# A change to a kernel

A Trainium2 kernel in raw Bass. Each change is traced through the code before it is run; then its result is given, and at the end why.

## The inputs

From the reference program:

~~~python
D_MODEL = 1024
BATCH = 1
SEQ = 256
DEPTH = 2
CHUNK = 64
N_A_LAYERS = max(1, DEPTH // 2)
N_B_LAYERS = DEPTH - N_A_LAYERS
N_HEADS = 16
HEAD_DIM = D_MODEL // N_HEADS
Q_BLOCK = 128
CONV_K = 31
N_EXPERTS = 16
N_GROUPS = 4
EXPERTS_PER_GROUP = N_EXPERTS // N_GROUPS
TOP_K = 2
D_EXPERT = D_MODEL
MOE_BLOCK = 256
ALPHA = (2.0 * DEPTH) ** 0.25
BETA = (8.0 * DEPTH) ** -0.25
LN_EPS = 1e-5
kernel_name = "yoco_conformer_fox_grouped_moe_deepnorm"
_drawn_inputs = setup_inputs
def setup_inputs(seed: int = 0) -> dict:
    key = jax.random.key(seed)
    ks = jax.random.split(key, 32)
    D, H, F, E = D_MODEL, N_HEADS, D_EXPERT, N_EXPERTS
    f32 = jnp.float32
    def nrm(i, shape, scale):
        return jax.random.normal(ks[i], shape, f32) * scale
    w_kvf = jnp.concatenate([
        nrm(20, (D, D), D ** -0.5),
        nrm(21, (D, D), BETA * D ** -0.5),
        nrm(22, (D, H), 0.1 * D ** -0.5)], axis=1)
    return {
        "x": nrm(0, (BATCH, SEQ, D), 1.0),
        "c": nrm(1, (BATCH, D), 1.0),
        "w_ada": nrm(2, (DEPTH, D, 6 * D), 0.1 * D ** -0.5),
        "b_ada": nrm(3, (DEPTH, 6 * D), 0.01),
        "ln_mix_g": 1.0 + nrm(4, (DEPTH, D), 0.02),
        "ln_mix_b": nrm(5, (DEPTH, D), 0.02),
        "ln_ffn_g": 1.0 + nrm(6, (DEPTH, D), 0.02),
        "ln_ffn_b": nrm(7, (DEPTH, D), 0.02),
        "w_pw1": nrm(8, (N_A_LAYERS, D, 2 * D), D ** -0.5),
        "b_pw1": nrm(9, (N_A_LAYERS, 2 * D), 0.01),
        "w_dw": nrm(10, (N_A_LAYERS, CONV_K, 1, D), CONV_K ** -0.5),
        "b_dw": nrm(11, (N_A_LAYERS, D), 0.01),
        "conv_ln_g": 1.0 + nrm(12, (N_A_LAYERS, D), 0.02),
        "conv_ln_b": nrm(13, (N_A_LAYERS, D), 0.02),
        "w_pw2": nrm(14, (N_A_LAYERS, D, D), BETA * D ** -0.5),
        "b_pw2": nrm(15, (N_A_LAYERS, D), 0.01),
        "w_ada_kv": nrm(16, (D, 2 * D), 0.1 * D ** -0.5),
        "b_ada_kv": nrm(17, (2 * D,), 0.01),
        "w_kvf": w_kvf,
        "b_f": 1.0 + 4.0 * jax.random.uniform(ks[23], (H,), f32),
        "w_q": nrm(24, (N_B_LAYERS, D, D), D ** -0.5),
        "w_o": nrm(25, (N_B_LAYERS, D, D), BETA * D ** -0.5),
        "router_w": nrm(26, (D, E), D ** -0.5),
        "router_b": nrm(27, (E,), 0.01),
        "w_gate": nrm(28, (DEPTH, E, D, F), D ** -0.5),
        "w_up": nrm(29, (DEPTH, E, D, F), D ** -0.5),
        "w_down": nrm(30, (DEPTH, E, F, D), BETA * F ** -0.5),
    }
def setup_inputs(seed=0):
    import zlib
    import numpy as np
    out = dict(_drawn_inputs(seed))
    spreads = {}
    factors = {'b_pw1': 3.617, 'conv_ln_g': 3.615, 'b_ada_kv': 4.046}
    for name, (base, spread) in spreads.items():
        noise = np.random.default_rng([zlib.crc32(name.encode()), seed]).standard_normal(out[name].shape)
        drawn = base * np.exp(spread * noise) if base else spread * noise
        out[name] = __import__('jax').numpy.asarray(drawn.astype(out[name].dtype))
    for name, factor in factors.items():
        out[name] = (out[name] * factor).astype(out[name].dtype)
    return out
~~~

## The kernel

This version passes the check below. Parts that the changes do not touch are left out, as marked.

~~~python
import collections
import math
from contextlib import ExitStack
import concourse.bass as bass
from concourse import mybir
F32 = mybir.dt.float32
I32 = mybir.dt.int32
ALU = mybir.AluOpType
ACT = mybir.ActivationFunctionType
AX = mybir.AxisListType
P = 128
# ... lines 12 to 17 stand in the diff
def trunk_kernel(nc, x, c, w_ada, b_ada, ln_mix_g, ln_mix_b, ln_ffn_g, ln_ffn_b,
                 w_pw1, b_pw1, w_dw, b_dw, conv_ln_g, conv_ln_b, w_pw2, b_pw2,
                 w_ada_kv, b_ada_kv, w_kvf, b_f, w_q, w_o,
                 router_w, router_b, w_gate, w_up, w_down, out):
    DEPTH, E, D, F = w_gate.shape
    SEQ = x.shape[1]
# ... lines 24 to 27 left out
    TT = SEQ // P
    KD = D // P
    KH = KD // 2
    HALF = D // 2
    PAD = TAPS - 1
# ... lines 33 to 38 stand in the diff
    FOURS = (TAPS + 3) // 4
    SHIFTED = SEQ + 4 * (FOURS - 1)
    ADA_G = 4
# ... lines 42 to 48 left out
    L_MOE0 = L_ADA1_G0 + ADA_G
# ... lines 50 to 54 left out
    L_WO = L_ADA1_G2 + ADA_G
    L_MOE1 = L_WO + 2
    LOADS = L_MOE1 + 6 * E
    EXTRA = 1
    home, earlier, visit, opens = [], [], [], {}
    waiting, last_in, visits = collections.deque(range(RING)), {}, collections.Counter()
    for i in range(LOADS):
# ... lines 62 to 66 left out
        if l is None:
            waiting = collections.deque(s for s in waiting if s < RING)
        s = waiting.popleft()
        waiting.append(s)
        home.append(s)
        earlier.append(None if i in opens else last_in.get(s))
        last_in[s] = i
        visits[s] += 1
        visit.append(visits[s])
    def halves(w):
        return w.rearrange("(h k p) f -> h p k f", h=2, p=P)
    def long_halves(w):
        return w.rearrange("(h p k) f -> h p k f", h=2, p=P)
    wide_ada = [[w_ada[l, :, g * 2048:(g + 1) * 2048].rearrange("(p j k) f -> j p k f", j=ADA_G, k=2)
# ... lines 81 to 87 left out
    wq_h = long_halves(w_q[0])
# ... lines 89 to 95 stand in the diff
            return ctx.enter_context(nc.sbuf_tensor(name, shape, dt))
        def sem(name):
            return ctx.enter_context(nc.semaphore(name))
        def slot(index):
            return ring[:, home[index], :] if home[index] < RING else spare
        ring = sb("ring", [P, RING, KH * D])
        xs = sb("xs", [P, TT, D])
        hs = sb("hs", [P, TT, D])
# ... lines 104 to 115 left out
        ident = sb("ident", [P, P])
        before = sb("before", [P, P])
        upto = sb("upto", [P, P])
# ... lines 119 to 125 stand in the diff
        eps = sb("eps", [P, 1])
# ... lines 127 to 133 left out
        r_sel = sb("r_sel", [P, TT, E])
        r_gs = sb("r_gs", [P, TT, GROUPS])
# ... lines 136 to 160 stand in the diff
        U = part(KD * (SEQ + PAD + 1), to="p (k t) -> p k t", k=KD)
        CV = part(KD * SEQ, to="p (k t) -> p k t", k=KD)
        colrows = part(D)
        brow = part(D)
        SG = part(2 * SEQ, to="p (b t) -> p b t", b=2)
        crstd = part(SEQ)
        taps4 = CV[:, KD - 1, :].rearrange("p (g k m) -> p g k m", g=4, k=KD)
        at[0] = 0
# ... lines 169 to 175 left out
        hflat = hs[:, :, :].rearrange("p t d -> p (t d)")
        PR = hflat[:, 0:1152].rearrange("p (b n) -> p b n", b=3)
        PRT = hflat[:, 1152:1920].rearrange("p (b n) -> p b n", b=2)
        at[0] = 3 * KD * SEQ
# ... lines 180 to 194 stand in the diff
        colrows_in = sem("colrows_in")
        c_in = sem("c_in")
        mods_zeroed = sem("mods_zeroed")
# ... lines 198 to 241 left out
        pos_done = sem("pos_done")
        routed = sem("routed")
        G_built = sem("G_built")
        GW_built = sem("GW_built")
        X_summed = sem("X_summed")
# ... lines 247 to 253 stand in the diff
        hh_turned = sem("hh_turned")
# ... lines 255 to 261 stand in the diff
        k_copied = sem("k_copied")
# ... lines 263 to 293 left out
            return tile[:, (n % SHIFTS) * SHIFTED:(n % SHIFTS + 1) * SHIFTED]
# ... lines 295 to 306 stand in the diff
            def load(index, source):
                if index in opens:
                    sp.wait_ge(logits_done, opens[index] + 1)
                elif earlier[index] is not None:
                    sp.wait_ge(half_free, earlier[index] + 1)
                where = slot(index)
# ... lines 313 to 319 stand in the diff
                    load(index + j, w[j])
            def load_pair(index, w):
                for h in range(2):
                    load(index + h, w[h])
# ... lines 324 to 328 left out
            sp.dma_start(cact[:, :], c.rearrange("o (p k) -> (o p) k", p=P)).then_inc(c_in, 16)
# ... lines 330 to 345 left out
        def _(pool):
# ... lines 347 to 349 left out
            pool.memset(ident[:, :], 0.0).then_inc(consts, 1)
            pool.memset(before[:, :], 1.0).then_inc(consts, 1)
            pool.memset(upto[:, :], 1.0).then_inc(consts, 1)
            pool.memset(cmask[:, :], 0.0).then_inc(consts, 1)
            pool.memset(ones[:, :], 1.0).then_inc(consts, 1)
# ... lines 355 to 366 stand in the diff
                               pattern=[[1, P]], channel_multiplier=-1).then_inc(consts, 1)
            pool.affine_select(out=upto[:, :], in_=upto[:, :], compare_op=ALU.is_ge, fill=0.0, base=0,
# ... lines 369 to 375 stand in the diff
            pool.memset(plus1[64:P, 1:2], 0.0).then_inc(consts, 1)
            pool.wait_ge(consts, CONSTS - 4)
            for s in range(4):
                pool.tensor_copy(lane[32 * s:32 * s + 32, :], ident[32 * s:32 * s + 32, 32 * s:32 * s + 32]).then_inc(consts, 1)
            pool.wait_ge(consts, CONSTS)
# ... lines 381 to 383 left out
            pool.dma_start(rbias[:, :], router_b.rearrange("(o e) -> o e", o=1).to_broadcast([P, E])).then_inc(router_in, 16)
# ... lines 385 to 390 left out
            for i, f in enumerate(CONV_PE):
                if i >= 2:
                    pool.wait_ge(shift_used, 4 * (i - 1))
                for q in range(4):
# ... lines 395 to 403 stand in the diff
                for q in range(4):
                    src = w.rearrange("(g q n) -> q g n", g=n, q=4)[q:q + 1]
                    act.dma_start(tile[32 * q:32 * q + 1, :, :], src).then_inc(signal, 16)
# ... lines 407 to 410 left out
            for r, w in ((0, w_dw[0, :, 0, :]), (ROW_BA, b_pw1.rearrange("o (r d) -> (o r) d", r=2)), (ROW_BDW, b_dw),
                         (ROW_LNG, conv_ln_g), (ROW_LNB, conv_ln_b)):
                act.dma_start(colrows[r:r + w.shape[0], :], w).then_inc(colrows_in, 16)
            act.wait_ge(c_in, 16)
            act.activation(cact[:, :], cact[:, :], ACT.Silu).then_inc(c_acted, 1)
# ... lines 416 to 421 left out
            def copy_hT():
                for b in (0, 2):
                    act.wait_ge(h_turned, 4 * turned[0] + b + 1)
                    act.activation(hT[:, 2 * b:2 * b + 2, :], PS[:, b, :].rearrange("p (k t) -> p k t", k=2),
                                   ACT.Copy).then_inc(hT_copied, 1)
                turned[0] += 1
            norms = [0]
            def layer_norm_root():
                l, of_moe = divmod(norms[0] // TT, 2)
                if of_moe:
                    act.wait_ge(sums_done, STRIPS * (l + 1))
                else:
# ... lines 434 to 440 stand in the diff
                for t in range(TT):
# ... lines 442 to 444 left out
            def moe(l):
# ... lines 446 to 491 stand in the diff
            for f in range(KD):
# ... lines 493 to 497 left out
            def take_shifted(n):
# ... lines 499 to 501 left out
                act.activation(shifted(n), PS[:, 1 + n % 3, 0:SHIFTED], ACT.Copy).then_inc(shift_copied, 1)
# ... lines 503 to 513 left out
            for k in range(KD):
                act.wait_ge(cen_ready, k + 1)
                act.activation(hflat[:, k * SEQ:(k + 1) * SEQ], CV[:, k, :], ACT.Square).then_inc(sq_ready, 1)
# ... lines 517 to 564 left out
        def _(pe):
# ... lines 566 to 642 left out
            def project_T(index, banks, done):
                for h in range(2):
# ... lines 645 to 654 left out
                    if h == 0:
                        last.then_inc(half_free, 1)
# ... lines 657 to 666 left out
            def moe(index, l):
# ... lines 668 to 681 left out
                pe.wait_ge(sel_ready, l + 1)
# ... lines 683 to 832 stand in the diff
            pe.wait_ge(c_spread, 1)
# ... lines 834 to 855 left out
            for f in range(KD):
                for g in range(2):
                    for j in range(4):
                        if f == g == 0:
                            arrived(L_PW1 + j)
                        for kk in range(2):
# ... lines 862 to 865 left out
                            if f == KD - 1 and g == 1 and kk == 1 and j < 3:
                                last.then_inc(half_free, 1)
# ... lines 868 to 1013 left out
        def _(dve):
            chain = [0]
            def link(ins):
                chain[0] += 1
                ins.then_inc(dchain, 1)
                dve.wait_ge(dchain, chain[0])
# ... lines 1020 to 1098 left out
            def moe(l):
# ... lines 1100 to 1103 left out
                dve.tensor_tensor(r_ex[:, :, :], r_p[:, :, :], r_s[:, :].unsqueeze(2).to_broadcast([P, TT, E]),
                                  ALU.subtract).then_inc(lmax_ready, 1)
# ... lines 1106 to 1119 left out
                link(dve.tensor_scalar(r_gs[:, :, :], r_gr[:, :, :], 1.0, None, ALU.is_lt))
                gb = r_gs[:, :, :].rearrange("p t g -> p (t g)").unsqueeze(2).to_broadcast([P, 2 * GROUPS, PER])
                dve.tensor_tensor(selg, selg, gb, ALU.mult).then_inc(sel_ready, 1)
                link(dve.tensor_tensor(wg, wg, gb, ALU.mult))
# ... lines 1124 to 1203 stand in the diff
            link(dve.memset(U[:, :, PAD + SEQ:PAD + SEQ + 1], 0.0))
            dve.wait_ge(consts, CONSTS)
            dve.wait_ge(c_acted, 1)
            dve.tensor_copy(crep[:, :, :], cact[:, :].unsqueeze(2).to_broadcast([P, KD, 32])).then_inc(c_spread, 1)
# ... lines 1208 to 1221 left out
            for step, f, *taps in DVE_STEPS:
                if step == "u":
                    dve.wait_ge(sig_ready, f + 1)
                    dve.scalar_tensor_tensor(out=U[:, f, PAD:PAD + SEQ], in0=PS[:, f, 0:SEQ],
                                             scalar=colv[:, f, ROW_BA:ROW_BA + 1], in1=SG[:, f % 2, :],
                                             op0=ALU.add, op1=ALU.mult).then_inc(u_ready, 1)
                    continue
                first, count = taps
                first = (first,) if isinstance(first, int) else first
                for i in range(count):
                    for fc, j0 in zip(f, first):
                        j = j0 + i
                        if j == 0:
                            dve.wait_ge(u_ready, fc + 1)
                            ins = dve.tensor_scalar(CV[:, fc, :], U[:, fc, 0:SEQ], colv[:, fc, 0:1],
                                                    colv[:, fc, ROW_BDW:ROW_BDW + 1], ALU.mult, ALU.add)
                        else:
                            dve.wait_ge(dchain, tap_done[fc])
                            ins = dve.scalar_tensor_tensor(out=CV[:, fc, :], in0=U[:, fc, j:j + SEQ],
# ... lines 1241 to 1320 left out
def kernel(**inputs):
# ... lines 1322 to 1331 left out
    shape = arrays["in_x_dram"].shape
# ... lines 1333 to 1336 left out
~~~

## The check

Each version is built for the chip and then run in the instruction-level simulator with its race detector on. The run must end, and the outputs must be finite and agree with the reference within bounds. A version can fail by a data race, a semaphore race, a deadlock, NaN or inf, wrong values, a read of memory that it has not written, or a refusal by the build. The simulator fills memory that was never written with NaN and refuses most reads of bytes that still belong to an earlier tile.

## Change 1, to the kernel above

~~~diff
--- before.py
+++ after.py
@@ -12,6 +12,7 @@
 BANK = 512
 SLOTS = 32
 STRIPS = 4
+MOST_BLOCKS = 32
 RING = 8
 MASKED = -1e30
 LN_EPS = 1e-5
@@ -33,6 +34,7 @@
     ALPHA = (2.0 * DEPTH) ** 0.25
     assert (D, F, TT, HD, E, DEPTH) == (1024, 1024, 2, 64, GROUPS * PER, 2)
     QUART = D // STRIPS
+    NC = QUART // P
     assert HALF == BANK and SLOTS * STRIPS == P
     ROW_BA, ROW_BB, ROW_BDW, ROW_LNG, ROW_LNB = range(TAPS, TAPS + 5)
     NROWS = TAPS + 5
@@ -89,7 +91,7 @@
     wo_h = halves(w_o[0])
     gate_h = w_gate.rearrange("l e (h p k) f -> (l e) h p k f", h=2, p=P)
     up_h = w_up.rearrange("l e (h p k) f -> (l e) h p k f", h=2, p=P)
-    down_h = w_down.rearrange("l e (h q p c) f -> (l e) h p q c f", h=2, q=2, c=2)
+    down_h = w_down.rearrange("l e (h q p c) f -> (l e) h p q c f", h=2, p=P, c=NC)
     ctx = ExitStack()
     with ctx:
         def sb(name, shape, dt=F32):
@@ -119,7 +121,9 @@
         ones = sb("ones", [P, P])
         ones_d = sb("ones_d", [P, P])
         lane = sb("lane", [P, 32])
-        slot1 = sb("slot1", [P, SEQ + SLOTS])
+        slots = sb("slots", [P, SLOTS])
+        limits = sb("limits", [P, SEQ // SLOTS])
+        ahead = sb("ahead", [P, E, E])
         cmask = sb("cmask", [P, P])
         plus1 = sb("plus1", [P, 3])
         later = sb("later", [P, 2 * GROUPS, PER])
@@ -136,25 +140,31 @@
         r_gc = sb("r_gc", [P, TT, GROUPS])
         r_gr = sb("r_gr", [P, TT, GROUPS])
         r_w = sb("r_w", [P, TT, E])
-        r_pos = sb("r_pos", [P, TT, E + 1])
-        r_wn = sb("r_wn", [P, TT, E + 1])
+        r_pos = sb("r_pos", [P, TT, E])
+        r_wn = sb("r_wn", [P, TT, E])
         r_s = sb("r_s", [P, TT])
-        r_over = sb("r_over", [1, E, SEQ // SLOTS])
-        r_n = sb("r_n", [1, E])
-        blocks_i = sb("blocks_i", [1, E], I32)
+        r_n = sb("r_n", [P, E])
+        r_start = sb("r_start", [P, E])
+        r_all = sb("r_all", [P, 1])
+        place = [sb(f"place{i}", [P, TT]) for i in range(2)]
+        share = [sb(f"share{i}", [P, TT]) for i in range(2)]
+        blocks_i = sb("blocks_i", [1, E + 1], I32)
         at = [0]
         def part(n, **kw):
             a = work[:, at[0]:at[0] + n]
             at[0] += n
             return a.rearrange(kw["to"], **{k: v for k, v in kw.items() if k != "to"}) if kw else a
         Xg = part(QUART)
-        XT = [part(QUART, to="p (c s) -> p c s", c=2) for _ in range(2)]
-        hh = [part(QUART) for _ in range(2)]
-        hhT = [part(QUART, to="p (c s) -> p c s", c=2) for _ in range(2)]
-        yb = [part(QUART) for _ in range(2)]
+        XT = part(QUART, to="p (c s) -> p c s", c=NC)
+        hh = part(QUART)
+        hhT = part(QUART, to="p (c s) -> p c s", c=NC)
+        yb = part(QUART)
         G = part(TT * SLOTS, to="p (t s) -> p t s", t=TT)
-        GW = part(TT * P, to="p (t r s) -> p t r s", t=TT, r=STRIPS)
-        GWT = [part(SEQ) for _ in range(2)]
+        GW = [part(TT * P, to="p (t r s) -> p t r s", t=TT, r=STRIPS) for _ in range(2)]
+        GWT = part(SEQ)
+        r_over = part(E * SEQ // SLOTS, to="p (e m) -> p e m", e=E)
+        r_before = part(E * E, to="p (e f) -> p e f", e=E)
+        r_hit = part(TT * E, to="p (t e) -> p t e", t=TT)
         assert at[0] <= 7168 + KD * SEQ - EXTRA * KH * D
         spare = work[:, 7168 + KD * SEQ - KH * D:7168 + KD * SEQ]
         at[0] = 0
@@ -180,15 +190,11 @@
         ltok, fq, rmax, nmax, rsum, rinv = (part(TT * HEADS, to="p (t h) -> p t h", t=TT) for _ in range(6))
         PS = ctx.enter_context(nc.psum_tensor("PS", [P, 8, BANK], F32))
         B_GATE, B_UP, B_Y, B_M = 4, 5, 6, 7
-        X_BANK = 6
-        Kind = collections.namedtuple("Kind", "tile gate up hh gw down")
-        def left(bank):
-            return PS[:, bank, 0:QUART]
-        def right(bank):
-            return PS[:, bank, QUART:2 * QUART]
-        ALONE = Kind(1, left(4), left(5), left(7), left(7), left(5))
-        FIRST = Kind(0, left(4), right(4), left(7), left(5), left(7))
-        SECOND = Kind(1, left(5), right(5), left(4), left(7), left(5))
+        gate_ps, up_ps, X_ps, XT_ps = (PS[:, b, 0:QUART] for b in (4, 5, 6, 7))
+        hhT_ps, y_ps, GWT_ps = gate_ps, up_ps, PS[:, 6, 0:SEQ]
+        def sums(t, s):
+            at = QUART * (STRIPS * t + s) if STRIPS == 2 else BANK * s + QUART * t
+            return PS[:, at // BANK, at % BANK:at % BANK + QUART]
         landed = [sem(f"landed{i}") for i in range(RING + EXTRA)]
         half_free = sem("half_free")
         consts = sem("consts")
@@ -247,7 +253,9 @@
         X_copied = sem("X_copied")
         X_turned = sem("X_turned")
         XT_copied = sem("XT_copied")
+        gate_half = sem("gate_half")
         gate_done = sem("gate_done")
+        up_half = sem("up_half")
         up_done = sem("up_done")
         sil_ready = sem("sil_ready")
         hh_ready = sem("hh_ready")
@@ -255,7 +263,14 @@
         hhT_copied = sem("hhT_copied")
         GW_turned = sem("GW_turned")
         GWT_copied = sem("GWT_copied")
+        down_half = sem("down_half")
         down_done = sem("down_done")
+        none_pending = sem("none_pending")
+        G_begun = sem("G_begun")
+        GW_begun = sem("GW_begun")
+        moved_on = sem("moved_on")
+        counted = sem("counted")
+        weighed = sem("weighed")
         sums_done = sem("sums_done")
         yb_copied = sem("yb_copied")
         k_done = sem("k_done")
@@ -295,12 +310,13 @@
         def stacks(i):
             tile = hs[:, :, :].rearrange("p t d -> p (t d)")
             return tile[:, (i % 2) * D:(i % 2 + 1) * D].rearrange("p (g m c) -> p g m c", g=4, c=32)
-        CONSTS = 21
+        CONSTS = 26
         COLROWS = 16 * 5
         LATER = 16 * 9
         ROUTER = 16 * 6
         ROWS = 16 * 4
         SPREADS0 = 10
+        COUNTED, WEIGHED = 6, 5
         block = ctx.enter_context(nc.Block())
         @block.sync
         def _(sp):
@@ -313,7 +329,7 @@
                 if len(source.shape) == 3:
                     where = where.rearrange("p (k f) -> p k f", k=source.shape[1])
                 else:
-                    where = where.rearrange("p (q c f) -> p q c f", q=2, c=2)
+                    where = where.rearrange("p (q c f) -> p q c f", q=source.shape[1], c=NC)
                 sp.dma_start(where, source).then_inc(landed[home[index]], 16)
             def load_wide(index, w):
                 for j in range(ADA_G):
@@ -355,12 +371,15 @@
             pool.memset(ones_d[:, :], 1.0 / D).then_inc(consts, 1)
             pool.memset(plus1[:, :], 1.0).then_inc(consts, 1)
             pool.memset(eps[:, :], LN_EPS).then_inc(consts, 1)
-            slot1i = hflat[:, 0:SEQ + SLOTS].bitcast(I32)
-            pool.iota(slot1i, [[1, SEQ + SLOTS]], base=1 - SLOTS, channel_multiplier=0).then_inc(consts, 1)
+            slots_i = hflat[:, 0:SLOTS].bitcast(I32)
+            pool.iota(slots_i, [[1, SLOTS]], base=1, channel_multiplier=0).then_inc(consts, 1)
+            limits_i = hflat[:, SLOTS:SLOTS + SEQ // SLOTS].bitcast(I32)
+            pool.iota(limits_i, [[SLOTS, SEQ // SLOTS]], base=0, channel_multiplier=0).then_inc(consts, 1)
+            pool.memset(ahead[:, :, :], float(SLOTS)).then_inc(consts, 1)
             for v in range(PER):
                 last = pool.memset(later[:, :, v:v + 1], float(PER - 1 - v))
             last.then_inc(consts, 1)
-            pool.wait_ge(consts, 10)
+            pool.wait_ge(consts, 12)
             pool.affine_select(out=ident[:, :], in_=ident[:, :], compare_op=ALU.not_equal, fill=1.0, base=0,
                                pattern=[[1, P]], channel_multiplier=-1).then_inc(consts, 1)
             pool.affine_select(out=before[:, :], in_=before[:, :], compare_op=ALU.is_gt, fill=0.0, base=0,
@@ -369,7 +388,12 @@
                                pattern=[[1, P]], channel_multiplier=-1).then_inc(consts, 1)
             pool.affine_select(out=cmask[:, :], in_=cmask[:, :], compare_op=ALU.is_ge, fill=MASKED, base=0,
                                pattern=[[-1, P]], channel_multiplier=1).then_inc(consts, 1)
-            pool.tensor_copy(slot1[:, :], slot1i).then_inc(consts, 1)
+            pool.tensor_copy(slots[:, :], slots_i).then_inc(consts, 1)
+            pool.tensor_copy(limits[:, :], limits_i).then_inc(consts, 1)
+            pool.affine_select(out=ahead[:, :, :], in_=ahead[:, :, :], compare_op=ALU.is_gt, fill=0.0, base=0,
+                               pattern=[[1, E], [-1, E]], channel_multiplier=0).then_inc(consts, 1)
+            pool.wait_ge(consts, CONSTS - 7)
+            pool.memset(limits[:, 0:1], -1.0).then_inc(consts, 1)
             pool.wait_ge(consts, CONSTS - 6)
             pool.memset(plus1[0:64, 0:1], 0.0).then_inc(consts, 1)
             pool.wait_ge(consts, CONSTS - 5)
@@ -395,9 +419,22 @@
                     last = pool.tensor_tensor(stacks(i)[:, q], lane[:, :].unsqueeze(1).to_broadcast([P, FOURS, 32]),
                                               taps4[:, q, f, :].unsqueeze(2).to_broadcast([P, FOURS, 32]), ALU.mult)
                 last.then_inc(stack_ready, 1)
+            def pass_tiles_on(l):
+                pool.wait_ge(routed, l + 1)
+                for e in range(E):
+                    blocks = pool.value_load(blocks_i[0:1, e:e + 1], min_val=1, max_val=SEQ // SLOTS)
+                    pool.reg_add(n_pool, n_pool, blocks)
+                    n = pool.snap(n_pool)
+                    for used in (gate_half, gate_done, up_half, up_done, down_half, down_done):
+                        pool.wait_ge(used, n)
+                        pool.sem_inc(half_free, 1)
+            n_pool = ctx.enter_context(pool.register("blocks_pool"))
+            pool.reg_mov(n_pool, 0)
+            pass_tiles_on(0)
             pool.wait_ge(spread_used, SPREADS0)
             for r, w in enumerate((ln_mix_g, ln_mix_b, ln_ffn_g, ln_ffn_b)):
                 pool.dma_start(lnrows[32 * r:32 * r + 1, :], w[1:2, :]).then_inc(rows_in[1], 16)
+            pass_tiles_on(1)
         @block.scalar
         def _(act):
             def load_bias(tile, w, n, signal):
@@ -434,7 +471,10 @@
                     act.wait_ge(y_ready, l + 1)
                 for t in range(TT):
                     if of_moe:
-                        y, dst = PS[:, 0:STRIPS, QUART * t:QUART * (t + 1)], hs[:, t, :].rearrange("p (b n) -> p b n", b=STRIPS)
+                        if STRIPS == 4:
+                            y, dst = PS[:, 0:STRIPS, QUART * t:QUART * (t + 1)], hs[:, t, :].rearrange("p (b n) -> p b n", b=STRIPS)
+                        else:
+                            y, dst = PS[:, 2 * t:2 * t + 2, :].rearrange("p b n -> p (b n)"), hs[:, t, :]
                     else:
                         y, dst = PS[:, 2 * t:2 * t + 2, :].rearrange("p b n -> p (b n)"), hs[:, t, :]
                     act.activation(dst, y, ACT.Copy).then_inc(y_read, 1)
@@ -446,46 +486,22 @@
                 act.wait_ge(lmax_ready, l + 1)
                 act.activation(r_ex[:, :, :], r_ex[:, :, :], ACT.Exp).then_inc(lexp_ready, 1)
                 def take_x(n):
-                    act.wait_ge(X_summed, n)
-                    act.activation(Xg, PS[:, X_BANK, 0:QUART], ACT.Copy).then_inc(X_copied, 1)
-                def silu(n, kind):
+                    act.wait_ge(X_summed, n + l)
+                    act.activation(Xg, X_ps, ACT.Copy).then_inc(X_copied, 1)
+                def block_of(n):
                     act.wait_ge(gate_done, n)
-                    act.activation(hh[kind.tile], kind.gate, ACT.Silu).then_inc(sil_ready, 1)
-                def take_hhT(n, kind):
+                    act.activation(hh, gate_ps, ACT.Silu).then_inc(sil_ready, 1)
+                    take_x(n + 1)
                     act.wait_ge(hh_turned, n)
-                    act.activation(hhT[kind.tile].rearrange("p c s -> p (c s)"), kind.hh, ACT.Copy).then_inc(hhT_copied, 1)
-                def take_y(n, kind):
+                    act.activation(hhT.rearrange("p c s -> p (c s)"), hhT_ps, ACT.Copy).then_inc(hhT_copied, 1)
                     act.wait_ge(down_done, n)
-                    act.activation(yb[kind.tile], kind.down, ACT.Copy).then_inc(yb_copied, 1)
-                def alone(n, more):
-                    silu(n, ALONE)
-                    if more:
-                        take_x(n + 1)
-                    take_hhT(n, ALONE)
-                    take_y(n, ALONE)
-                    act.reg_add(n_act, n_act, 1)
-                def pair(n, more):
-                    take_x(n + 1)
-                    silu(n, FIRST)
-                    silu(n + 1, SECOND)
-                    if more:
-                        take_x(n + 2)
-                    take_hhT(n, FIRST)
-                    take_hhT(n + 1, SECOND)
-                    take_y(n, FIRST)
-                    take_y(n + 1, SECOND)
-                    act.reg_add(n_act, n_act, 2)
+                    act.activation(yb, y_ps, ACT.Copy).then_inc(yb_copied, 1)
                 act.wait_ge(routed, l + 1)
                 take_x(act.snap(n_act) + 1)
-                for e in range(E):
-                    blocks = act.value_load(blocks_i[0:1, e:e + 1], min_val=1, max_val=SEQ // SLOTS)
-                    with act.If(blocks < 2):
-                        alone(act.snap(n_act) + 1, e < E - 1)
-                    with act.If(blocks > 1):
-                        with act.If(blocks > 2):
-                            with act.Fori(0, blocks - 2):
-                                alone(act.snap(n_act) + 1, True)
-                        pair(act.snap(n_act) + 1, e < E - 1)
+                blocks = act.value_load(blocks_i[0:1, E:E + 1], min_val=E, max_val=MOST_BLOCKS)
+                with act.Fori(0, blocks):
+                    block_of(act.snap(n_act) + 1)
+                    act.reg_add(n_act, n_act, 1)
             n_act = ctx.enter_context(act.register("blocks_act"))
             act.reg_mov(n_act, 0)
             copy_hT()
@@ -683,150 +699,85 @@
                 pe.matmul(PS[:, B_UP, 0:E], before[:, :], r_sel[:, 0, :], start=True, stop=True)
                 pe.matmul(PS[:, B_UP, E:2 * E], ones[:, :], r_sel[:, 0, :], start=True, stop=False)
                 pe.matmul(PS[:, B_UP, E:2 * E], before[:, :], r_sel[:, 1, :], start=False, stop=True)
-                pe.matmul(PS[0:1, B_M, 0:E], ones[:, 0:1], r_sel[:, 0, :], start=True, stop=False)
-                pe.matmul(PS[0:1, B_M, 0:E], ones[:, 0:1], r_sel[:, 1, :], start=False,
-                          stop=True).then_inc(pos_done, 1)
+                pe.matmul(PS[:, B_M, 0:E], ones[:, :], r_sel[:, 0, :], start=True, stop=False)
+                pe.matmul(PS[:, B_M, 0:E], ones[:, :], r_sel[:, 1, :], start=False, stop=True).then_inc(pos_done, 1)
                 if l == 0:
                     for j in range(ADA_G // 2, ADA_G):
                         ada_load(L_ADA1_G0, j, B_Y)
                 if l == 0:
                     zero_sums()
                     pe.wait_ge(ada_added, 5)
-                def leave(ins, gone):
-                    if gone:
-                        ins.then_inc(half_free, gone)
-                def sum_x(n, gone=0):
-                    pe.wait_ge(G_built, n)
+                def sum_x(n):
+                    pe.wait_ge(G_built, n + l)
                     for t in range(TT):
                         for q in range(STRIPS):
-                            last = pe.matmul(PS[SLOTS * q:SLOTS * (q + 1), X_BANK, 0:QUART], G[:, t, :],
+                            last = pe.matmul(X_ps[SLOTS * q:SLOTS * (q + 1), :], G[:, t, :],
                                              hs[:, t, q * QUART:(q + 1) * QUART], start=(t == 0),
                                              stop=(t == TT - 1), tile_position=(0, SLOTS * q),
                                              skip_group_check=True)
-                            if t == q == 0:
-                                leave(last, gone)
                     last.then_inc(X_summed, 1)
                 def turn_x(n):
-                    pe.wait_ge(X_copied, n)
-                    for cc in range(2):
-                        last = pe.transpose(PS[:, X_BANK, QUART + cc * P:QUART + (cc + 1) * P],
-                                            Xg[:, cc * P:(cc + 1) * P], ident[:, :])
+                    pe.wait_ge(X_copied, n + l)
+                    for cc in range(NC):
+                        last = pe.transpose(XT_ps[:, cc * P:(cc + 1) * P], Xg[:, cc * P:(cc + 1) * P], ident[:, :])
                     last.then_inc(X_turned, 1)
-                def strips(load, h, rows, dst, gone=0, signal=None):
+                def strips(load, h, rows, dst, signal):
                     arrived(load + h)
                     for kk in range(KH):
-                        q, cc = 2 * h + kk // 2, kk % 2
+                        q, cc = divmod(KH * h + kk, NC)
                         for s in range(STRIPS):
                             last = pe.matmul(dst[SLOTS * s:SLOTS * (s + 1), :], rows[:, cc, SLOTS * q:SLOTS * (q + 1)],
                                              quarter(load + h, kk, KH)[:, QUART * s:QUART * (s + 1)],
                                              start=(h == 0 and kk == 0), stop=(h == 1 and kk == KH - 1),
                                              tile_position=(0, SLOTS * s), skip_group_check=True)
-                            if kk == s == 0:
-                                leave(last, gone)
-                    if signal is not None:
-                        last.then_inc(signal, 1)
-                def turn_hh(n, kind, gone=0):
+                    last.then_inc(signal, 1)
+                def turn_hh(n):
                     pe.wait_ge(hh_ready, n)
-                    columns = hh[kind.tile].rearrange("s (p c) -> s c p", c=2)
-                    for cc in range(2):
-                        last = pe.transpose(kind.hh[:, cc * P:(cc + 1) * P], columns[:, cc, :], ident[:, :])
-                        if cc == 0:
-                            leave(last, gone)
+                    columns = hh.rearrange("s (p c) -> s c p", c=NC)
+                    for cc in range(NC):
+                        last = pe.transpose(hhT_ps[:, cc * P:(cc + 1) * P], columns[:, cc, :], ident[:, :])
                     last.then_inc(hh_turned, 1)
-                def turn_gw(n, kind, gone=0):
+                def turn_gw(n):
                     pe.wait_ge(GW_built, n)
                     for t in range(TT):
-                        last = pe.transpose(kind.gw[:, t * P:(t + 1) * P],
-                                            GW[:, t, :, :].rearrange("p r s -> p (r s)"), ident[:, :])
-                        if t == 0:
-                            leave(last, gone)
+                        last = pe.transpose(GWT_ps[:, t * P:(t + 1) * P],
+                                            GW[0][:, t, :, :].rearrange("p r s -> p (r s)"), ident[:, :])
                     last.then_inc(GW_turned, 1)
-                def combine(n, kind, closes=False):
+                def combine(n, closes=False):
                     pe.wait_ge(yb_copied, n)
                     pe.wait_ge(GWT_copied, n)
                     for t in range(TT):
                         for s in range(STRIPS):
-                            last = pe.matmul(PS[:, s, QUART * t:QUART * (t + 1)],
-                                      GWT[kind.tile][SLOTS * s:SLOTS * (s + 1), t * P:(t + 1) * P],
-                                      yb[kind.tile][SLOTS * s:SLOTS * (s + 1), :], start=False,
+                            last = pe.matmul(sums(t, s),
+                                      GWT[SLOTS * s:SLOTS * (s + 1), t * P:(t + 1) * P],
+                                      yb[SLOTS * s:SLOTS * (s + 1), :], start=False,
                                       stop=(closes and t == TT - 1), tile_position=(SLOTS * s, 0),
                                       skip_group_check=True)
                             if closes and t == TT - 1:
                                 last.then_inc(sums_done, 1)
-                def open_gate(n, load):
-                    pe.wait_ge(XT_copied, n)
-                    strips(load, 0, XT[0], ALONE.gate)
-                def alone(n, load, frees, more, pending):
-                    if pending:
-                        combine(n - 1, ALONE)
-                    strips(load, 1, XT[0], ALONE.gate, signal=gate_done)
-                    strips(load + 2, 0, XT[0], ALONE.up, gone=2 * frees)
-                    strips(load + 2, 1, XT[0], ALONE.up, gone=frees, signal=up_done)
-                    if more:
-                        sum_x(n + 1, gone=frees)
-                        turn_hh(n, ALONE)
-                        turn_x(n + 1)
-                    else:
-                        turn_hh(n, ALONE, gone=frees)
+                def block_of(n, load):
+                    pe.wait_ge(XT_copied, n + l)
+                    strips(load, 0, XT, gate_ps, gate_half)
+                    combine(n)
+                    strips(load, 1, XT, gate_ps, gate_done)
+                    strips(load + 2, 0, XT, up_ps, up_half)
+                    strips(load + 2, 1, XT, up_ps, up_done)
+                    sum_x(n + 1)
+                    turn_hh(n)
+                    turn_x(n + 1)
+                    turn_gw(n)
                     pe.wait_ge(hhT_copied, n)
-                    strips(load + 4, 0, hhT[1], ALONE.down)
-                    strips(load + 4, 1, hhT[1], ALONE.down, gone=frees, signal=down_done)
-                    turn_gw(n, ALONE, gone=frees)
-                    pe.reg_add(n_pe, n_pe, 1)
-                def pair(n, load, more, pending):
-                    sum_x(n + 1)
-                    if pending:
-                        combine(n - 1, ALONE)
-                    turn_x(n + 1)
-                    strips(load, 1, XT[0], FIRST.gate, signal=gate_done)
-                    pe.wait_ge(XT_copied, n + 1)
-                    strips(load, 0, XT[1], SECOND.gate)
-                    strips(load, 1, XT[1], SECOND.gate, signal=gate_done)
-                    pe.wait_ge(sil_ready, n)
-                    strips(load + 2, 0, XT[0], FIRST.up, gone=2)
-                    pe.wait_ge(sil_ready, n + 1)
-                    strips(load + 2, 0, XT[1], SECOND.up)
-                    strips(load + 2, 1, XT[0], FIRST.up, gone=1, signal=up_done)
-                    strips(load + 2, 1, XT[1], SECOND.up, signal=up_done)
-                    if more:
-                        sum_x(n + 2, gone=1)
-                        turn_hh(n, FIRST)
-                    else:
-                        turn_hh(n, FIRST, gone=1)
-                    turn_hh(n + 1, SECOND)
-                    if more:
-                        turn_x(n + 2)
-                    turn_gw(n, FIRST)
-                    pe.wait_ge(hhT_copied, n)
-                    strips(load + 4, 0, hhT[0], FIRST.down)
-                    pe.wait_ge(hhT_copied, n + 1)
-                    pe.wait_ge(GWT_copied, n)
-                    strips(load + 4, 0, hhT[1], SECOND.down)
-                    strips(load + 4, 1, hhT[0], FIRST.down, gone=1, signal=down_done)
-                    strips(load + 4, 1, hhT[1], SECOND.down, signal=down_done)
-                    pe.wait_ge(yb_copied, n)
-                    turn_gw(n + 1, SECOND, gone=1)
-                    combine(n, FIRST)
-                    pe.reg_add(n_pe, n_pe, 2)
+                    strips(load + 4, 0, hhT, y_ps, down_half)
+                    strips(load + 4, 1, hhT, y_ps, down_done)
                 pe.wait_ge(routed, l + 1)
-                first = pe.snap(n_pe) + 1
-                sum_x(first)
-                turn_x(first)
+                sum_x(pe.snap(n_pe) + 1)
+                turn_x(pe.snap(n_pe) + 1)
                 for e in range(E):
-                    load, more, pending = index + 6 * e, e < E - 1, e > 0
                     blocks = pe.value_load(blocks_i[0:1, e:e + 1], min_val=1, max_val=SEQ // SLOTS)
-                    open_gate(pe.snap(n_pe) + 1, load)
-                    with pe.If(blocks < 2):
-                        alone(pe.snap(n_pe) + 1, load, 1, more, pending)
-                    with pe.If(blocks > 1):
-                        with pe.If(blocks > 2):
-                            with pe.Fori(0, blocks - 2):
-                                alone(pe.snap(n_pe) + 1, load, 0, True, pending)
-                                if not pending:
-                                    combine(pe.snap(n_pe), ALONE)
-                                open_gate(pe.snap(n_pe) + 1, load)
-                        pair(pe.snap(n_pe) + 1, load, more, pending)
-                combine(pe.snap(n_pe), ALONE, closes=True)
+                    with pe.Fori(0, blocks):
+                        block_of(pe.snap(n_pe) + 1, index + 6 * e)
+                        pe.reg_add(n_pe, n_pe, 1)
+                combine(pe.snap(n_pe) + 1, closes=True)
             n_pe = ctx.enter_context(pe.register("blocks_pe"))
             pe.reg_mov(n_pe, 0)
             pe.wait_ge(consts, CONSTS)
@@ -1124,80 +1075,87 @@
                 link(dve.tensor_reduce(r_s[:, :], r_w[:, :, :], AX.X, ALU.add))
                 link(dve.reciprocal(r_s[:, :], r_s[:, :]))
                 link(dve.tensor_tensor(r_wn[:, :, 0:E], r_w[:, :, :], r_s[:, :].unsqueeze(2).to_broadcast([P, TT, E]), ALU.mult))
+                dve.memset(GWT, 0.0).then_inc(none_pending, 1)
+                if l == 0:
+                    dve.memset(yb, 0.0).then_inc(none_pending, 1)
+                dve.wait_ge(none_pending, 2 + l)
+                if l == 0:
+                    dve.sem_inc(yb_copied, 1)
+                    dve.sem_inc(GWT_copied, 1)
                 dve.wait_ge(pos_done, l + 1)
                 dve.wait_ge(sel_ready, l + 1)
-                link(dve.scalar_tensor_tensor(out=r_pos[:, :, 0:E],
-                                              in0=PS[:, B_UP, 0:TT * E].rearrange("p (t e) -> p t e", t=TT),
-                                              scalar=1.0, in1=r_sel[:, :, :], op0=ALU.add, op1=ALU.mult))
-                cnt = PS[0:1, B_M, 0:E]
-                NB = SEQ // SLOTS
-                limits = slot1[0:1, SLOTS - 1:SLOTS - 1 + SEQ].rearrange("o (m s) -> o m s", s=SLOTS)[:, :, 0]
-                link(dve.tensor_tensor(r_over[:, :, :], cnt.unsqueeze(2).to_broadcast([1, E, NB]),
-                                       limits.unsqueeze(1).to_broadcast([1, E, NB]), ALU.is_gt))
+                link(dve.tensor_tensor(r_over[:, :, :], PS[:, B_M, 0:E].unsqueeze(2).to_broadcast([P, E, SEQ // SLOTS]),
+                                       limits[:, :].unsqueeze(1).to_broadcast([P, E, SEQ // SLOTS]), ALU.is_gt))
                 link(dve.tensor_reduce(r_n[:, :], r_over[:, :, :], AX.X, ALU.add))
-                link(dve.tensor_scalar(blocks_i[:, :], r_n[:, :], 1.0, None, ALU.max))
+                dve.tensor_copy(blocks_i[:, 0:E], r_n[0:1, :]).then_inc(counted, 1)
+                dve.tensor_reduce(r_all[:, :], r_n[:, :], AX.X, ALU.add).then_inc(counted, 1)
+                link(dve.tensor_tensor(r_before[:, :, :], ahead[:, :, :],
+                                       r_n[:, :].unsqueeze(1).to_broadcast([P, E, E]), ALU.mult))
+                link(dve.tensor_reduce(r_start[:, :], r_before[:, :, :], AX.X, ALU.add))
+                link(dve.scalar_tensor_tensor(out=r_pos[:, :, :],
+                                              in0=PS[:, B_UP, 0:TT * E].rearrange("p (t e) -> p t e", t=TT), scalar=1.0,
+                                              in1=r_start[:, :].unsqueeze(1).to_broadcast([P, TT, E]),
+                                              op0=ALU.add, op1=ALU.add))
+                link(dve.tensor_tensor(r_pos[:, :, :], r_pos[:, :, :], r_sel[:, :, :], ALU.mult))
+                dve.tensor_reduce(place[0][:, :], r_pos[:, :, :], AX.X, ALU.max).then_inc(counted, 1)
+                dve.tensor_reduce(place[1][:, :], r_pos[:, :, :], AX.X, ALU.add).then_inc(counted, 1)
+                dve.wait_ge(counted, COUNTED * l + 4)
+                dve.tensor_copy(blocks_i[:, E:E + 1], r_all[0:1, :]).then_inc(counted, 1)
+                dve.tensor_tensor(place[1][:, :], place[1][:, :], place[0][:, :], ALU.subtract).then_inc(counted, 1)
+                dve.wait_ge(counted, COUNTED * (l + 1))
                 dve.sem_inc(routed, 1)
+                def build_G(n):
+                    for t in range(TT):
+                        last = dve.tensor_scalar(G[:, t, :], slots[:, :], place[0][:, t:t + 1], None, ALU.is_equal)
+                    last.then_inc(G_begun, 1)
+                    dve.wait_ge(G_begun, n + l)
+                    for t in range(TT):
+                        last = dve.scalar_tensor_tensor(out=G[:, t, :], in0=slots[:, :], scalar=place[1][:, t:t + 1],
+                                                        in1=G[:, t, :], op0=ALU.is_equal, op1=ALU.add)
+                    last.then_inc(G_built, 1)
+                def build_GW(n):
+                    every = slots[:, :].unsqueeze(1).to_broadcast([P, STRIPS, SLOTS])
+                    for i in range(2):
+                        for t in range(TT):
+                            last = dve.tensor_scalar(GW[i][:, t, :, :], every, place[i][:, t:t + 1], share[i][:, t:t + 1],
+                                                     ALU.is_equal, ALU.mult)
+                    last.then_inc(GW_begun, 1)
+                    dve.wait_ge(GW_begun, n)
+                    dve.tensor_tensor(GW[0], GW[0], GW[1], ALU.add).then_inc(GW_built, 1)
+                def take_xT(n):
+                    dve.wait_ge(X_turned, n + l)
+                    dve.tensor_copy(XT.rearrange("p c s -> p (c s)"), XT_ps).then_inc(XT_copied, 1)
+                def block_of(n):
+                    build_GW(n)
+                    for i in range(2):
+                        last = dve.tensor_scalar(place[i][:, :], place[i][:, :], float(SLOTS), None, ALU.subtract)
+                    last.then_inc(moved_on, 1)
+                    dve.wait_ge(moved_on, n)
+                    build_G(n + 1)
+                    dve.wait_ge(up_done, n)
+                    dve.wait_ge(sil_ready, n)
+                    dve.tensor_tensor(hh, hh, up_ps, ALU.mult).then_inc(hh_ready, 1)
+                    take_xT(n + 1)
+                    dve.wait_ge(GW_turned, n)
+                    dve.tensor_copy(GWT, GWT_ps).then_inc(GWT_copied, 1)
+                build_G(dve.snap(n_dve) + 1)
                 if l == 0:
                     add_ada(modv[1], 0, B_Y)
-                def slots_of(end_slot):
-                    return slot1[:, bass.ds(end_slot, SLOTS)]
-                def build_G(e, end_slot):
-                    for t in range(TT):
-                        last = dve.tensor_scalar(G[:, t, :], slots_of(end_slot), r_pos[:, t, e:e + 1], None,
-                                                 ALU.is_equal)
-                    last.then_inc(G_built, 1)
-                def build_GW(e, end_slot):
-                    slots = slots_of(end_slot).unsqueeze(1).to_broadcast([P, STRIPS, SLOTS])
-                    for t in range(TT):
-                        last = dve.tensor_scalar(GW[:, t, :, :], slots, r_pos[:, t, e:e + 1],
-                                                 r_wn[:, t, e:e + 1], ALU.is_equal, ALU.mult)
-                    last.then_inc(GW_built, 1)
-                def take_xT(n, second):
-                    dve.wait_ge(X_turned, n)
-                    dve.tensor_copy(XT[second].rearrange("p c s -> p (c s)"), PS[:, X_BANK, QUART:2 * QUART]).then_inc(XT_copied, 1)
-                def times_up(n, kind):
-                    dve.wait_ge(up_done, n)
-                    dve.wait_ge(sil_ready, n)
-                    dve.tensor_tensor(hh[kind.tile], hh[kind.tile], kind.up, ALU.mult).then_inc(hh_ready, 1)
-                def take_weights(n, kind):
-                    dve.wait_ge(GW_turned, n)
-                    dve.tensor_copy(GWT[kind.tile], kind.gw).then_inc(GWT_copied, 1)
-                def alone(n, e, slot_end, next_e, next_end):
-                    build_GW(e, slot_end)
-                    if next_e is not None:
-                        build_G(next_e, next_end)
-                    times_up(n, ALONE)
-                    if next_e is not None:
-                        take_xT(n + 1, 0)
-                    take_weights(n, ALONE)
+                dve.tensor_tensor(r_hit[:, :, :], r_pos[:, :, :],
+                                  place[0][:, :].unsqueeze(2).to_broadcast([P, TT, E]), ALU.is_equal).then_inc(weighed, 1)
+                dve.wait_ge(weighed, WEIGHED * l + 1)
+                dve.tensor_tensor(r_hit[:, :, :], r_hit[:, :, :], r_wn[:, :, :], ALU.mult).then_inc(weighed, 1)
+                dve.wait_ge(weighed, WEIGHED * l + 2)
+                dve.tensor_reduce(share[0][:, :], r_hit[:, :, :], AX.X, ALU.add).then_inc(weighed, 1)
+                dve.tensor_tensor(r_wn[:, :, :], r_wn[:, :, :], r_hit[:, :, :], ALU.subtract).then_inc(weighed, 1)
+                dve.wait_ge(weighed, WEIGHED * l + 4)
+                dve.tensor_reduce(share[1][:, :], r_wn[:, :, :], AX.X, ALU.add).then_inc(weighed, 1)
+                dve.wait_ge(weighed, WEIGHED * (l + 1))
+                take_xT(dve.snap(n_dve) + 1)
+                blocks = dve.value_load(blocks_i[0:1, E:E + 1], min_val=E, max_val=MOST_BLOCKS)
+                with dve.Fori(0, blocks):
+                    block_of(dve.snap(n_dve) + 1)
                     dve.reg_add(n_dve, n_dve, 1)
-                def pair(n, e, slot_end, next_e):
-                    build_G(e, slot_end)
-                    build_GW(e, slot_end - SLOTS)
-                    take_xT(n + 1, 1)
-                    if next_e is not None:
-                        build_G(next_e, SLOTS)
-                    times_up(n, FIRST)
-                    times_up(n + 1, SECOND)
-                    if next_e is not None:
-                        take_xT(n + 2, 0)
-                    take_weights(n, FIRST)
-                    build_GW(e, slot_end)
-                    take_weights(n + 1, SECOND)
-                    dve.reg_add(n_dve, n_dve, 2)
-                dve.wait_ge(routed, l + 1)
-                build_G(0, SLOTS)
-                take_xT(dve.snap(n_dve) + 1, 0)
-                for e in range(E):
-                    next_e = e + 1 if e < E - 1 else None
-                    blocks = dve.value_load(blocks_i[0:1, e:e + 1], min_val=1, max_val=SEQ // SLOTS)
-                    with dve.If(blocks < 2):
-                        alone(dve.snap(n_dve) + 1, e, SLOTS, next_e, SLOTS)
-                    with dve.If(blocks > 1):
-                        with dve.If(blocks > 2):
-                            with dve.Fori(0, blocks - 2) as j:
-                                alone(dve.snap(n_dve) + 1, e, (j + 1) * SLOTS, e, (j + 2) * SLOTS)
-                        pair(dve.snap(n_dve) + 1, e, blocks * SLOTS, next_e)
             n_dve = ctx.enter_context(dve.register("blocks_dve"))
             dve.reg_mov(n_dve, 0)
             dve.memset(U[:, :, 0:PAD], 0.0)
~~~

### Trace

1. Hunks in order.
- `MOST_BLOCKS = 32`, `NC = 2`; `down_h` and its tile view are spelled with `NC`.
- Constants: `slot1` is replaced by `slots`, `limits`, `ahead`; `CONSTS` goes from 21 to 26.
- Router tiles: `r_n` and `r_start` cover all partitions; `place`, `share`, `r_all` are new; `blocks_i` gains column E.
- Work parts: single `XT`, `hh`, `hhT`, `yb`, `GWT`; two `GW`; `r_over` moves there, `r_before` and `r_hit` are new.
- PSUM: gate in bank 4, up 5, X 6, XT 7; `hhT_ps` in 4, `y_ps` in 5, `GWT_ps` in 6; `sums` in 0-3.
- Ten new semaphores.
- Pool: `pass_tiles_on` now raises `half_free` for the expert tiles.
- ACT, PE, DVE: one uniform `block_of` replaces `alone`/`pair`.

2. Constants. Increments: eight memsets, two iotas, `ahead`, `later` give 12, matching `pool.wait_ge(consts, 12)`. Four selects, two copies and the `ahead` select give 19 = `CONSTS - 7`. The `limits` memset gives 20, the `plus1` memsets 21 and 22, four lane copies 26. Every wait matches.

3. Sizes. Five 256-wide parts are 1280 elements; `G` 64, two `GW` 512, `GWT` 256, `r_over` 128, `r_before` 256, `r_hit` 32: 2528 against the assert's 5120. The separate tiles shrink: `slot1` (1152 bytes) and the old `r_over` (512) go, `ahead` brings 1024. Space is no issue.

4. Slot numbers. `ahead[e,f]` keeps 32 where e - f > 0, so `r_start[e]` is 32 times the blocks of earlier experts. `limits` is -1, 32, 64, ..., so an empty expert still counts one block. With 512 assignments the total is at most 16 + 16 = 32 = `MOST_BLOCKS`. `r_pos` is position + 1 + start on selected experts; max gives one place, sum minus max the other. This needs two experts per token; the selection lines are partly left out, but `TOP_K` is 2. `share[0]` takes the weight where `r_pos` equals `place[0]`, `share[1]` the remainder. `place` first moves in the loop, after `weighed` is complete.

5. Same-engine reads on DVE. The Trainium skill says the Vector pipeline drain does not make a read after a write safe, so each needs a wait. `counted` reaches 4 before `r_all` and `place` are read, then 6 before `routed`. `weighed` goes 1, 2, 4, 5 with waits at each. `build_G` waits `G_begun`, `build_GW` waits `GW_begun`, and `moved_on` stands before `build_G(n + 1)`. All are covered.

6. Are the offsets by layer right? Layer 0 makes N0 + 1 `build_G` calls, one before the loop and one per block. In layer 1 the first has n = N0 + 1 and is call N0 + 2 = n + l. `X_summed`, `X_copied`, `X_turned`, `XT_copied` follow the same count. `GW_begun`, `gate_done` and `moved_on` count once per block and use n alone. `none_pending` is 2, then 3.

7. First block, n = 1. `combine(1)` needs `yb_copied` and `GWT_copied` at 1. DVE raises both after `none_pending` confirms the zeros. ACT's own raise of `yb_copied` comes only after `down_done` 1, which PE issues after `combine(1)`, so no other increment can meet that wait. The product is zero. In a middle block, `combine(n)` adds block n - 1. The last is added by `combine(pe.snap(n_pe) + 1, closes=True)`.

8. Layer 1's first `combine`: `yb` is not cleared again, and its two semaphores already stand at N0 + 1. Can PE read `GWT` before the memset? `XT_copied` at n + l stands before it and is raised by DVE later than the memset. `yb` holds whatever the attention left, multiplied by zero; finite values give zero. The attention layout is left out, but layer 0 wrote those bytes, so they are not unwritten.

9. PSUM banks through a block. Bank 4: `silu` reads gate; PE transposes hh there only after `hh_ready`, which follows `sil_ready`; the next gate comes after `hhT_copied`. Bank 5: DVE reads up before `hh_ready`, down strips follow; the next up follows `combine(n + 1)`, which waits for `yb_copied` n + 1. Bank 6: `turn_x(n + 1)` waits for `X_copied` before `turn_gw(n)` overwrites X; the next `sum_x` follows a wait for `GWT_copied` n + 1. Bank 7: `XT_copied` gates the next `turn_x`. The ada sums in bank 6 are closed by `pe.wait_ge(ada_added, 5)`.

10. SBUF reuse. `XT` is rewritten only after `X_turned` n + 1 + l, issued after the up strips of block n; matmuls complete in order by the Trainium skill's tensor page. `hh` is rewritten after `hh_turned`, `hhT` after `down_done`, `GW[0]` after `GW_turned`, `G` after `X_turned`. The extra last `sum_x` reads `hs` before `sums_done` lets ACT rewrite it.

11. Circular waits? PE's `sum_x(n + 1)` needs `G_built`, which DVE raises before waiting for `up_done`. ACT copies X before waiting for `hh_turned`; DVE's `hh_ready` needs only `up_done` and `sil_ready`. Nothing closes a circle. Pool's layer-1 row DMAs stand behind layer 0's MoE; the lines that wait for `rows_in[1]` are left out, so an early consumer cannot be excluded.

12. Tile release. Per expert, Pool waits six counters at its last block and raises `half_free` six times in load order. At the start these follow PE's earlier raises, since `gate_half` comes later on PE. At the end of layer 0, can PE raise `half_free` for the next load X before Pool has raised it for X - 1? X's own landing needs only the release of the tile formerly in its slot, several loads back. The printed lines do not tie PE's next raise to Pool's last. If nothing hidden does, a wait of SP could in principle count PE's raise in place of Pool's. Pool's delay is a few instructions after `down_done`, while PE must still pass `combine`. No tile would be overwritten early either: PE's completed use of X implies the earlier uses are over. So this is only a possible semaphore race.

13. `blocks_i` in layer 1: PE, ACT and Pool have read layer 0's counts. Pool's final load precedes its row DMAs, whose `rows_in[1]` serves layer 1's normalisation, which the second routing depends on.

14. Weighing. Arithmetic, counters, banks and buffers close on the printed lines. The riskiest new access is `combine` on `GWT` and `yb`, closed in layer 0 by `none_pending` and in layer 1 by `pe.wait_ge(XT_copied, n + l)`. The open points are the shared `half_free` after layer 0, which would show as a semaphore race, and then a hidden early wait on `rows_in[1]`. Neither is certain, so the forecast is a pass, with moderate confidence.

Verdict before the run: it passes the check (chance of passing: 62 in 100).

### Result

The version failed with a semaphore race.

~~~text
SemaphoreRace: PE (I-4903) increments semaphore 109:half_free from 122 to 123 and is not ordered after SP (I-292)'s wait for it >= 115, which can be met by Pool (I-937) (incremented it to 115) and also by this update: on hardware the wait may pass after either.
~~~

## Trying a fix

Step 12 names it: SP's wait for 115 counts Pool's release, yet PE's raise from 122 to 123 follows neither that wait nor Pool's raise. One cure is to let PE learn that Pool has finished. A signal after `pass_tiles_on` orders every later PE raise at one place.

~~~diff
--- before.py
+++ after.py
@@ -255,4 +255,5 @@
         XT_copied = sem("XT_copied")
         gate_half = sem("gate_half")
+        tiles_passed = sem("tiles_passed")
         gate_done = sem("gate_done")
         up_half = sem("up_half")
@@ -429,4 +430,5 @@
                         pool.wait_ge(used, n)
                         pool.sem_inc(half_free, 1)
+                pool.sem_inc(tiles_passed, 1)
             n_pool = ctx.enter_context(pool.register("blocks_pool"))
             pool.reg_mov(n_pool, 0)
@@ -779,4 +781,5 @@
                         pe.reg_add(n_pe, n_pe, 1)
                 combine(pe.snap(n_pe) + 1, closes=True)
+                pe.wait_ge(tiles_passed, l + 1)
             n_pe = ctx.enter_context(pe.register("blocks_pe"))
             pe.reg_mov(n_pe, 0)
~~~

Pool raises `tiles_passed` after all its releases of a layer, and PE waits for it before leaving `moe`, so PE's later raises follow the increments that SP counted. Pool needs only `down_done`, which PE raised earlier, so the wait closes no circle. One more semaphore should fit. What remains is a fault behind this one, such as the late `rows_in[1]` or layer 1's stale `yb`. Chance of passing: 80 in 100.

The patched version passed the check.

The run confirms that PE's wait on `tiles_passed`, which Pool raises after all of a layer's releases, cures the fault; the patched version was not run on a chip. It gives up PE's freedom to go on before Pool's last releases. The wait after layer 1 orders no later load, since `LOADS = L_MOE1 + 6 * E` ends with those tiles. No hunk was tested alone. Pool's releases need more than `down_done`: they also wait for `routed`, for the other five counters and, before layer 1's, for `spread_used`; the run ended, so PE's new wait closed no circle in it. The line of PE's raise to 123 and the load behind SP's wait for 115 are left out; that the raise stands after layer 0's `moe` is inferred from the counts, and the pass agrees with it.

## Why change 1 failed

The check's rule for a wait for at least a count decides: an increment that the wait did not count and that could meet the wait has to come after that wait or after the increments it counted. Before the change PE raised the expert tiles too, through `leave`, so its queue order supplied this.

A chip would probably be unharmed (not run): PE's matmuls complete in program order, and Pool raises only after PE's signals.

The trace in hindsight. Step 12 found the place: "The printed lines do not tie PE's next raise to Pool's last." It then set it aside because "Pool's delay is a few instructions", an argument from timing. The check asks for an ordering, not for the likelier schedule. It also used the absence of early overwriting to downgrade the matter to "only a possible semaphore race"; that argument speaks for the chip's data, while the stated check fails a semaphore race as such.

Step 14 then wrote "Neither is certain" and forecast a pass.

Step 1's "Ten new semaphores" is a miscount: the diff adds nine, which has no bearing on the fault. The arithmetic of steps 2 and 3 recounts correctly. Step 11's question about `rows_in[1]` was no reported fault: the patched version leaves those row loads behind `pass_tiles_on(0)` too.

To carry over. When a change moves some increments of a cumulative semaphore to a second engine, check that every increment that a wait does not count comes after that wait or after the increments it counted. One that follows neither, and could meet the wait, fails this check even if the total could never release a tile early.
